# A change to a kernel

A Trainium2 kernel in Tile for eight cores. Each change is traced through the code before it is run; then its result is given, and at the end why.

## The inputs

From the reference program:

~~~python
D_MODEL = 1024
BATCH = 1
SEQ = 256
DEPTH = 1
DEC_BATCH = 1
DEC_SEQ = 2048
PAST_LEN = 512
GRID_W = 64
N_HEADS = 4
HEAD_DIM = 64
V_DIM = 2 * HEAD_DIM
ATTN_WIDTH = N_HEADS * V_DIM
QK_WIDTH = N_HEADS * 2 * HEAD_DIM
N_FOUR_GROUPS = 4
FOUR_GROUP = 128
FOUR_WIDTH = N_FOUR_GROUPS * FOUR_GROUP
PROJ_WIDTH = 2 * QK_WIDTH + ATTN_WIDTH + FOUR_WIDTH
MIX_WIDTH = ATTN_WIDTH + FOUR_WIDTH
D_FF = 4 * D_MODEL
ROPE_BASE = 10000.0
ROPE_AXIS_DIM = HEAD_DIM // 2
Q_BLOCK = 128
EPS = 1e-6
kernel_name = "hybrid_diffattn_fnet_prefix_dit_step"
_drawn_inputs = setup_float32
def setup_float32(seed: int = 0) -> dict:
    key = jax.random.key(0)
    ks = jax.random.split(key, 24)
    f32 = jnp.float32
    nrm = lambda k, shape, s: (jax.random.normal(k, shape, f32) * s)
    return {
        'x_prompt': nrm(ks[0], (BATCH, SEQ, D_MODEL), 1.0),
        'x_sample': nrm(ks[1], (DEC_BATCH, DEC_SEQ, D_MODEL), 1.0),
        'c': nrm(ks[2], (DEC_BATCH, D_MODEL), 1.0),
        'cache_k': nrm(ks[3], (DEC_BATCH, DEPTH, PAST_LEN, N_HEADS, 2, HEAD_DIM), 1.0),
        'cache_v': nrm(ks[4], (DEC_BATCH, DEPTH, PAST_LEN, N_HEADS, V_DIM), 1.0),
        'c_ctx': nrm(ks[5], (D_MODEL,), 1.0),
        'w_mod': nrm(ks[6], (DEPTH, D_MODEL, 6 * D_MODEL), 0.5 * D_MODEL ** -0.5),
        'b_mod': nrm(ks[7], (DEPTH, 6 * D_MODEL), 0.02),
        'norm1_g': 1.0 + nrm(ks[8], (DEPTH, D_MODEL), 0.02),
        'w_in': nrm(ks[9], (DEPTH, D_MODEL, PROJ_WIDTH), D_MODEL ** -0.5),
        'q_norm_g': 1.0 + nrm(ks[10], (DEPTH, HEAD_DIM), 0.02),
        'k_norm_g': 1.0 + nrm(ks[11], (DEPTH, HEAD_DIM), 0.02),
        'lambda_q1': nrm(ks[12], (DEPTH, HEAD_DIM), 0.1),
        'lambda_k1': nrm(ks[13], (DEPTH, HEAD_DIM), 0.1),
        'lambda_q2': nrm(ks[14], (DEPTH, HEAD_DIM), 0.1),
        'lambda_k2': nrm(ks[15], (DEPTH, HEAD_DIM), 0.1),
        'subln_g': 1.0 + nrm(ks[16], (DEPTH, V_DIM), 0.02),
        'w_four': nrm(ks[17], (DEPTH, N_FOUR_GROUPS, FOUR_GROUP, FOUR_GROUP), FOUR_GROUP ** -0.5),
        'w_out': nrm(ks[18], (DEPTH, MIX_WIDTH, D_MODEL), MIX_WIDTH ** -0.5),
        'norm2_g': 1.0 + nrm(ks[19], (DEPTH, D_MODEL), 0.02),
        'w1': nrm(ks[20], (DEPTH, D_MODEL, D_FF), D_MODEL ** -0.5),
        'w2': nrm(ks[21], (DEPTH, D_FF, D_MODEL), D_FF ** -0.5),
    }
def setup_float32(seed=0):
    import zlib
    import numpy as np
    out = dict(_drawn_inputs(seed))
    spreads = {}
    factors = {'cache_k': 4.783,
     'cache_v': 4.024,
     'norm1_g': 3.117,
     'q_norm_g': 8.0,
     'k_norm_g': 2.759,
     'lambda_q1': 8.0,
     'lambda_k1': 3.667,
     'lambda_q2': 64.0,
     'lambda_k2': 8.0,
     'subln_g': 23.943,
     'norm2_g': 6.17}
    for name, (base, spread) in spreads.items():
        noise = np.random.default_rng([zlib.crc32(name.encode()), seed]).standard_normal(out[name].shape)
        drawn = base * np.exp(spread * noise) if base else spread * noise
        out[name] = __import__('jax').numpy.asarray(drawn.astype(out[name].dtype))
    for name, factor in factors.items():
        out[name] = (out[name] * factor).astype(out[name].dtype)
    return out
def setup_inputs():
    return {k: jnp.asarray(v).astype(jnp.bfloat16) for k, v in setup_float32(0).items()}
~~~

## The kernel

This version passes the check below. Parts that the changes do not touch are left out, as marked.

~~~python
import math
import numpy as np
import ml_dtypes
from concourse import mybir
import concourse.bass as bass
from concourse.masks import make_identity
BF = mybir.dt.bfloat16
F32 = mybir.dt.float32
HF = mybir.dt.float16
ACTF = mybir.ActivationFunctionType
OP = mybir.AluOpType
AX = mybir.AxisListType
G8 = [list(range(8))]
EPS = 1e-6
LAM_INIT = 0.8 - 0.6 * math.exp(-0.3 * 0)
def input_shard_spec():
    hd = ("core_a", "core_b")
    al = ("core_a", "core_b", "hbm")
    return {
        "x_sample": (None, al, None),
        "cache_k": (None, None, None, hd, None, None),
        "cache_v": (None, None, None, hd, None),
        "w_four": (None, hd, None, None),
    }
def _tables():
# ... lines 26 to 42 left out
    N = 2048
# ... lines 44 to 68 left out
def kernel(tc, ins, outs):
# ... lines 70 to 82 left out
    with contextlib.ExitStack() as st:
        P = st.enter_context(tc.sbuf_pool(name="cst", bufs=1))
        W = st.enter_context(tc.sbuf_pool(name="wk", bufs=2))
        PS = st.enter_context(tc.psum_pool(name="ps", bufs=2))
        PA = st.enter_context(tc.psum_pool(name="pa", bufs=1))
# ... lines 88 to 91 left out
        KB = 1024
        W4 = {"pT": (0, 3), "ac": (6144, 2), "oo": (10304, 2), "to": (12352, 2), "sqo": (13376, 2), "on": (14400, 2), "rl": (10400, 2)}
        def R4T(shape, dt, name):
            off, bufs = W4[name]
            return R4.tile(shape, dt, name=name, tag=name, offset=off, bufs=bufs)
        place = {
# ... lines 98 to 105 left out
            "mixT": (R3, 9216), "bm": (R1, 80 * KB), "cr": (R1, 80 * KB + 1536), "vr": (R1, 80 * KB + 1792), "rope": (R2, 46 * KB), "snd_a": (R3, 13824), "rx_a": (R3, 13824 + 2048),
            "snd_c": (R3, 0), "rx_c": (R3, 2560), "x2T": (R3, 0),
        }
        place.update({"h2": (R4, 0), "sq2": (R4, 4640), "rb2": (R4, 9248), "sqf": (R4, 12704), "sqs": (R4, 13856)})
# ... lines 110 to 112 left out
        def T(shape, dt=BF, name=None):
            if name in place:
                pl, off = place[name]
                return pl.tile(shape, dt, name=name, tag=name, offset=off)
            return P.tile(shape, dt, name=name, tag=name)
        def tmp(shape, dt, name):
            off = {"sq": 0, "sqp": 53 * KB, "kn": 54 * KB, "t1": 56 * KB, "t2": 58 * KB, "qn": 54 * KB,
                   "sqh": 40 * KB, "lnh": 36 * KB, "rst": 32 * KB}[name]
            pl = R3 if name == "sq" else R1 if name in ("sqh", "lnh", "rst") else R2
            return pl.tile(shape, dt, name=name, tag=name, offset=off, bufs=1 if name == "sqp" else 2)
        PE_ = mybir.EngineType.PE
# ... lines 124 to 131 left out
        def rsqrt(out_ap, in_ap, inv_n):
            ln = W.tile([128, 288], F32, name="ln", tag="ln")
            n = in_ap.free_size()
            s.activation(ln[:, 0:n], in_ap, ACTF.Ln, scale=inv_n, bias=epsT[:])
            s.activation(out_ap, ln[:, 0:n], ACTF.Exp, scale=-0.5)
# ... lines 137 to 159 left out
        def load_sec(sec):
            dma(out=win[:, :, sec * 512:(sec + 1) * 512], in_=wind[:, :, sec * 512:(sec + 1) * 512])
# ... lines 162 to 175 left out
        v.memset(mb[:], 0.0)
        xT = T([128, 8, 288], BF, "xT")
        xpn = T([128, 1024], HF, "xpn")
        def transpose_rows(src, np_, dst, cp):
            pt = PS.tile([128, 1024], BF, name="tp", tag="tp", bufs=2)
            ptv_ = pt[:, 0:8 * np_].rearrange("p (k n) -> p k n", k=8)
            for k in range(8):
                t.transpose(ptv_[:, k, :], src[:, k * 128:(k + 1) * 128], ident[0:np_, 0:np_])
            cp(dst, ptv_)
        hT = T([128, 8, 256], HF, "hT")
        hpT = T([128, 8, 128], HF, "hpT")
        ALL_ = {PE_, mybir.EngineType.DVE, mybir.EngineType.Activation, mybir.EngineType.Pool, mybir.EngineType.SP}
        ms = tc.manual_schedule(engines=ALL_)
        ms.__enter__()
        for _ in range(8):
            wu = PS.tile([128, 2, 512], F32, name="sTw", tag="sT", bufs=2)
            t.matmul(wu[:, 0, :], lhsT=ones[:], rhs=ones[:].unsqueeze(1).to_broadcast([128, 4, 128]), start=True, stop=True)
        ptv = PS.tile([128, 1024], BF, name="tp", tag="tp", bufs=2)
# ... lines 194 to 197 left out
        s.activation(ev[:], ct[:], ACTF.Exp, scale=-1.0)
        v.tensor_scalar(ev[:], ev[:], 1.0, None, op0=OP.add)
        v.reciprocal(ev[:], ev[:])
        sil = T([128, 8, 2], BF, "sil")
        v.tensor_tensor(sil[:].rearrange("p k c -> p c k"), ct[:].rearrange("p (c k) -> p c k", c=2),
                        ev[:].rearrange("p (c k) -> p c k", c=2), op=OP.mult)
        def warm(n):
            for _ in range(n):
                wu = PS.tile([128, 2, 512], F32, name="sTw", tag="sT", bufs=2)
                t.matmul(wu[:, 0, :], lhsT=ones[:], rhs=ones[:].unsqueeze(1).to_broadcast([128, 4, 128]), start=True, stop=True)
# ... lines 208 to 213 left out
        ptx = PS.tile([128, 2, 512], F32, name="sTx", tag="sT", bufs=2)
# ... lines 215 to 218 left out
        pm = PS.tile([128, 512], F32, name="mm", tag="mm", bufs=2)
# ... lines 220 to 229 left out
        pth = [PS.tile([128, 1024], HF, name="tp", tag="tp", bufs=2) for _ in range(2)]
        ptn = [p_[:].rearrange("p (k n) -> p k n", k=4) for p_ in pth]
        for j in range(2):
            v.tensor_scalar(xn[:, j, :], xt[:, j, :], rsx[:, j:j + 1], None, op0=OP.mult)
            for k in range(8):
                t.transpose(ptn[k // 4][:, k % 4, j * 128:(j + 1) * 128], xn[:, j, k * 128:(k + 1) * 128], ident16[:])
        s.copy(xT[:, 0:4, 0:256], ptxv[:, 0:4, :])
        v.tensor_copy(xT[:, 4:8, 0:256], ptxv[:, 4:8, :])
        ptv = PS.tile([128, 512], F32, name="mm", tag="mm", bufs=2)
        ptv = ptv[:].bitcast(BF)
# ... lines 240 to 248 left out
        VE = T([128, 20, 130], BF, "VE")
# ... lines 250 to 285 left out
        modv = mods[:].rearrange("p r (j c) -> p (r j) c", c=2)
        modw = mods2[:].rearrange("p r (j c) -> p (r j) c", c=2)
        A1 = T([128, 8, 2], F32, "A1")
        A2 = T([128, 8, 2], F32, "A2")
        def scales(dst, mod, go):
            v.tensor_scalar(dst[:], mod, 1.0, None, op0=OP.add)
            v.tensor_tensor(dst[:], dst[:], vt[:, go:go + 8].unsqueeze(2).to_broadcast([128, 8, 2]), op=OP.mult)
        scales(A1, modv[:, 8:16, :], 0)
        for k in (0, 4, 1, 5, 2, 6, 3, 7):
# ... lines 295 to 297 left out
            else:
                v.tensor_scalar(hT[:, k, :], src, A1[:, k, 0:1], modv[:, k, 0:1], op0=OP.mult, op1=OP.add)
        snd_kq = T([128, 8, 384], HF, "snd_kq")
        rx_kq = T([128, 8, 384], HF, "rx_kq")
# ... lines 302 to 307 left out
        def h2v(ap):
            return ap.rearrange("p (h n) -> p h n", h=2)
        def qk_a(sec, hp, h):
            if h == 0:
                if sec == 1:
                    pk_ = PS.tile([128, 2, 512], F32, name="sTk", tag="sT", bufs=2)
                    pk_ = pk_[:, 0, :]
                else:
                    pk_ = PS.tile([128, 512], F32, name="mm", tag="mm", bufs=2)
# ... lines 317 to 327 left out
        def qk_b(sec, hp):
            ssb = PS.tile([128, 512], F32, name="tpr", tag="tp", bufs=2)
# ... lines 330 to 340 left out
        def qk_c(sec, hp):
            kn, t1 = qk_st[sec, hp]
            pr = PS.tile([128, 512], F32, name="tpr", tag="tp", bufs=2)
# ... lines 344 to 346 left out
            if sec == 1:
                ko_ = kqv[:, 2 * hp:2 * hp + 2, 0, 0:256]
                v.tensor_tensor(ko_, h2v(t1[:]), h2v(t2[:]), op=OP.add)
                g.tensor_copy(kqv[:, 2 * hp:2 * hp + 2, 1, 0:256], ko_)
            else:
                v.tensor_tensor(kqv[:, 2 * hp:2 * hp + 2, :, 256:384],
                                t1[:].rearrange("p (h x n) -> p h x n", h=2, x=2),
                                t2[:].rearrange("p (h x n) -> p h x n", h=2, x=2), op=OP.add)
        vf_ps = {}
        def vf(sec, dst, par, ks=range(8)):
            if ks[0] == 0:
                if sec == 2:
                    pp = PS.tile([128, 2, 512], F32, name="sTv", tag="sT", bufs=2)
                    pp = pp[:, 0, :]
                else:
                    pp = PS.tile([128, 512], F32, name="mm", tag="mm", bufs=2)
# ... lines 363 to 372 left out
        def send(sb, rb_, stream, kw):
            with tc.collective(stream=stream, replica_groups=G8, shared_outs=[rb_], sems=1) as cc:
                (r0,) = cc.sems
                cc.remote_dma_broadcast_einops(rb_, sb, remote_sem=r0, **kw)
                cc.wait_inc(r0, 16, acquire=[rb_])
        A2A = dict(rearrange="R p S f -> S p R f")
        AG = dict(repeat="R p f -> S p R f")
# ... lines 380 to 389 left out
        def prompt_proj():
            pp = PS.tile([128, 512], F32, name="tpr", tag="tp", bufs=2)
# ... lines 392 to 397 left out
            ss = W.tile([128, 8], F32, name="ssh", tag="ssh")
            v.reduce_sum(ss[:, 0:4], sq_[:], axis=AX.X)
            rs = W.tile([128, 8], F32, name="rsh", tag="rsh")
# ... lines 401 to 406 left out
        def prompt_rx():
            g.tensor_copy(VEp[:, 0, 0:128], snd_kv[:, 128:256])
            g.tensor_copy(fpr[:, 0, :], snd_kv[:, 256:384])
            other = rx_kv[:, bass.ds(head * 2 + 1 - half, 1), :].squeeze(1)
            g.tensor_copy(qkp[:, 1, 128:256], other[:, 384:512].bitcast(HF))
            g.tensor_copy(VEp[:, 1, 0:128], other[:, 128:256])
            g.tensor_copy(fpr[:, 1, :], other[:, 256:384])
        def prompt_tr():
            pt = PS.tile([128, 1024], HF, name="tp", tag="tp", bufs=2)
            for j in range(2):
                t.transpose(pt[:, j * 128:(j + 1) * 128], qkp[:, j, 128:256], ident16[:])
            t.transpose(pt[:, 256:384], qkp[:, 0, 0:128], ident16[:])
            v.tensor_copy(KTp[:].rearrange("p a b -> p (a b)"), pt[:, 0:256])
            v.tensor_copy(QTp[:], pt[:, 256:384])
# ... lines 421 to 427 left out
        def max_unit(qsel, ch, outs_):
            w = ch[0].free_size()
            for m in range(2):
                sp = PS.tile([128, 512], F32, name="tpr", tag="tp", bufs=2)
                t.matmul(sp[:, 0:w], lhsT=qsel[m], rhs=ch[m], start=True, stop=True)
                v.reduce_max(outs_[m], sp[:, 0:w], axis=AX.X)
        def put_max(mx, nqt, row):
            v.tensor_scalar(mb[:, 0:nqt, :].rearrange("p q (a b) -> p q a b", a=2)[:, :, :, 0], mx, -1.0, None, op0=OP.mult)
            tpm = PS.tile([128, 1024], HF, name="tp", tag="tp", bufs=2)
            for qt in range(nqt):
                t.transpose(tpm[0:64, qt * 128:(qt + 1) * 128], mb[:, qt, :], ident16[:])
            for m in range(2):
                v.tensor_copy(row[0:1, m, 0:nqt * 128], tpm[32 * m:32 * m + 1, 0:nqt * 128])
        def scores(q, nqt, K, k0, row=None, bias=None):
            wq = nqt * 128
            sT = PS.tile([128, 2, 2, 256], F32, name="sT", tag="sT", bufs=2)
# ... lines 444 to 455 left out
        def weigh(acc, pT, nqt, Vx, k0, nkt):
            for i in range(2):
                kt = k0 + i
                for m in range(2):
                    for qt in range(nqt):
                        t.matmul(acc[qt][:, m * 129:(m + 1) * 129], lhsT=pT[:, m, i, qt * 128:(qt + 1) * 128],
                                 rhs=Vx[:, kt, 0:129], start=(kt == 0 and m == 0), stop=(kt == nkt - 1),
                                 skip_group_check=True)
        def finish(acc, nqt, dests, st_, last=False):
# ... lines 465 to 471 left out
            rz = W.tile([128, 2, 2], F32, name="rz", tag="rz")
            zz = [a.rearrange("p (m e) -> p m e", m=2)[:, :, 128] for a in ac]
            oo = R4T([128, 2, 128], F32, "oo")
            sso = W.tile([128, 2], F32, name="sso", tag="sso")
            rso = W.tile([128, 2], F32, name="rso", tag="rso")
# ... lines 477 to 487 left out
            for qt in range(nqt):
                if st_ is not None:
                    zle = W.tile([128, 2], F32, name="zle", tag="zle")
                    v.tensor_scalar(zle[:], zz[qt], 1e36, None, op0=OP.is_le)
                    v.scalar_tensor_tensor(st_[:, qt, 0:2], zz[qt], 1e-30, zle[:], op0=OP.is_ge, op1=OP.mult)
                v.scalar_tensor_tensor(oo[:, qt, :], ac[qt][:, 0:128], rz[:, qt, 0:1], tos[qt][:], op0=OP.mult, op1=OP.add)
            def squares():
                for qt in range(nqt):
                    sqo = R4T([128, 128], F32, "sqo")
                    s.activation(sqo[:], oo[:, qt, :], ACTF.Square, accum_out=sso[:, qt:qt + 1])
            def scale():
                if st_ is not None:
                    v.tensor_scalar(st_[:, :, 2], sso[:, 0:nqt], 3e38, None, op0=OP.is_le)
                    if last:
                        flag()
                rsqrt(rso[:, 0:nqt], sso[:, 0:nqt], 1.0 / 128)
                for qt in range(nqt):
                    v.tensor_scalar(on[:, qt, :], oo[:, qt, :], rso[:, qt:qt + 1], None, op0=OP.mult)
            def tail():
                po = PS.tile([128, 1024], BF, name="tp", tag="tp", bufs=2)
                for qt in range(nqt):
                    t.transpose(po[:, qt * 128:(qt + 1) * 128], on[:, qt, :], ident[:])
                for qt in range(nqt):
                    d, shp = dests[qt]
                    src = po[:, qt * 128:(qt + 1) * 128]
                    if shp:
                        src = src.rearrange("p (o i) -> p o i", o=shp)
                    v.tensor_scalar(d, src, sub[:], None, op0=OP.mult)
# ... lines 516 to 545 left out
        pt = PS.tile([128, 1024], BF, name="tp", tag="tp", bufs=2)
# ... lines 547 to 555 left out
        pt2 = PS.tile([128, 512], F32, name="tpr", tag="tp", bufs=2)
        t.matmul(pt2[:, 0:2], lhsT=mmean[:], rhs=mxb[:], start=True, stop=True)
        v.reduce_sum(shift[:], pt2[:, 0:2], axis=AX.X)
        pth = PS.tile([128, 1024], HF, name="tp", tag="tp", bufs=2)
        for k in range(8):
            t.transpose(pth[:, k * 128:(k + 1) * 128], xpn[:, k * 128:(k + 1) * 128], ident16[:])
        for k in range(8):
            v.tensor_scalar(hpT[:, k, :], pth[:, k * 128:(k + 1) * 128], A1[:, k, 1:2], modv[:, k, 1:2], op0=OP.mult, op1=OP.add)
        vf(3, snd_f, 1, range(0, 3))
        lp = T([128, 2, 64], F32, "lp")
# ... lines 566 to 572 left out
        g.tensor_scalar(sub[:], vt[:, 16:17], 1.0 - LAM_INIT, None, op0=OP.mult)
        def consts_b():
            v.reduce_sum(ls[:], lp[:], axis=AX.X)
            s.activation(ls[:], ls[:], ACTF.Exp)
            v.tensor_tensor(nlam[:], ls[:, 1:2], ls[:, 0:1], op=OP.subtract)
            v.tensor_scalar(nlam[:], nlam[:], -LAM_INIT, None, op0=OP.add)
        gm = T([128, 4, 128], BF, "gm")
        v.memset(VE[:, :, 128:129], 1.0)
        v.memset(VEp[:, :, 128:129], 1.0)
        gt = T([1, 1], BF, "gt")
        chunks = [[KTc[m * 64:(m + 1) * 64, :] for m in range(2)]]
        for j in range(4):
            chunks.append([rx_kq[m * 64:(m + 1) * 64, 2 * j:2 * j + 2, 0:256] for m in range(2)])
        mxf = T([128, 2, 2, 5], F32, "mxf")
        mxr = T([128, 2, 2], F32, "mxr")
        rowq = T([1, 2, 256], HF, "rowq")
        rowp = T([1, 2, 128], HF, "rowp")
        def qsel(b, qt):
            return [rx_kq[m * 64:(m + 1) * 64, 2 * b + qt, 256:384] for m in range(2)]
        def qblk(b):
            return [rx_kq[m * 64:(m + 1) * 64, 2 * b:2 * b + 2, 256:384] for m in range(2)]
        def ktile(m, kt):
            if kt < 4:
                return KTc[m * 64:(m + 1) * 64, kt * 128:(kt + 1) * 128]
            r, j = divmod(kt - 4, 2)
            return rx_kq[m * 64:(m + 1) * 64, r, j * 128:(j + 1) * 128]
        v.tensor_copy(VE[:, 4:20, 0:128], rx_v[:].rearrange("p r (a e) -> p (r a) e", a=2))
        hold = {}
        def m2(j):
            pp = PS.tile([128, 512], F32, name="tpr", tag="tp", bufs=2)
            for k in range(8):
                t.matmul(pp[:, 0:2], lhsT=wm2[:, k, j * 128:(j + 1) * 128], rhs=sil[:, k, :], start=(k == 0), stop=False)
            t.matmul(pp[:, 0:2], lhsT=bm[0:1, 256 + j * 128:256 + (j + 1) * 128], rhs=ones[0:1, 0:2], start=False, stop=True)
            v.tensor_copy(modl2[:, 2 * j:2 * j + 2], pp[:, 0:2])
            if j == 3:
                send(modl2[:], mods2[:], "m2", AG)
        def f_ch():
            pg = PS.tile([128, 512], F32, name="tpr", tag="tp", bufs=2)
            for j in range(2):
                t.matmul(pg[:, j * 128:(j + 1) * 128], lhsT=dch[:, j, :], rhs=wf[:], start=True, stop=True)
            for j in range(4):
                v.tensor_scalar(gm[:, j, :], pg[:, (j // 2) * 128:(j // 2 + 1) * 128], 1.0 if j % 2 == 0 else -1.0, None, op0=OP.mult)
        def f_out():
            vf(3, snd_f, 1, range(3, 8))
            send(snd_f[:], rx_f[:], "f", A2A)
        uvp = T([128, 256], BF, "uvp")
        mxp = T([128, 1, 2], F32, "mxp")
        feo = T([128, 2, 4, 2, 128], BF, "feo")
        eo = [T([128, 2, 2, 256], BF, f"eo{p}") for p in range(2)]
        pst_ = {}
        def f_p1():
            pf = PS.tile([128, 512], F32, name="tpr", tag="tp", bufs=2)
            for j in range(2):
                t.matmul(pf[:, 0:256], lhsT=fpr[:, j, :], rhs=dftp[:, j, :], start=(j == 0), stop=(j == 1))
            v.tensor_copy(uvp[:], pf[:, 0:256])
        def f_p2():
            pf2 = PS.tile([128, 512], F32, name="tpr", tag="tp", bufs=2)
            t.matmul(pf2[:, 0:128], lhsT=gm[:, 0, :], rhs=uvp[:, 0:128], start=True, stop=False)
            t.matmul(pf2[:, 0:128], lhsT=gm[:, 3, :], rhs=uvp[:, 128:256], start=False, stop=True)
            v.tensor_copy(snd_c[:, :, 144:160], pf2[:, 0:128].rearrange("p (o i) -> p o i", o=8))
        def f_eo():
            rfv = rx_f[:].rearrange("p r (a e) -> p r a e", a=2)
            v.tensor_tensor(feo[:, 0], rfv[:, 0:4], rfv[:, 4:8], op=OP.add)
            v.tensor_tensor(feo[:, 1], rfv[:, 0:4], rfv[:, 4:8], op=OP.subtract)
            v.tensor_copy(gt[:], feo[0:1, 1, 0, 0, 0:1])
        def f_n(p, e):
            pe = PS.tile([128, 512], F32, name="tpr", tag="tp", bufs=2)
            for c in range(4):
                t.matmul(pe[:], lhsT=feo[:, p, c, e, :], rhs=dft[:, p, e, c, :], start=(c == 0), stop=(c == 3))
            v.tensor_copy(eo[p][:, e].rearrange("p a b -> p (a b)"), pe[:])
        def f_mix(p):
            py = PS.tile([128, 512], F32, name="tpr", tag="tp", bufs=2)
            for lh in range(2):
                oc, os_ = (0, 3) if lh == 0 else (1, 2)
                o = py[:, lh * 256:(lh + 1) * 256]
                t.matmul(o, lhsT=gm[:, 0, :], rhs=eo[p][:, 0, 0, :], start=True, stop=False)
                t.matmul(o, lhsT=gm[:, 3, :], rhs=eo[p][:, 0, 1, :], start=False, stop=False)
                t.matmul(o, lhsT=gm[:, oc, :], rhs=eo[p][:, 1, 0, :], start=False, stop=False)
                t.matmul(o, lhsT=gm[:, os_, :], rhs=eo[p][:, 1, 1, :], start=False, stop=True)
            v.tensor_copy(snd_c[:, :, p * 64:(p + 1) * 64], py[:].rearrange("p (r i) -> p r i", r=8))
        def p_s():
            max_unit([QTp[m * 64:(m + 1) * 64, :] for m in range(2)],
                     [KTp[m * 64:(m + 1) * 64].rearrange("p a b -> p (a b)") for m in range(2)],
                     [mxp[:, 0, m:m + 1] for m in range(2)])
        def p_put():
            put_max(mxp[:], 1, rowp)
        def p_sc():
            pst_["p"] = scores([QTp[m * 64:(m + 1) * 64, :] for m in range(2)], 1,
                               lambda m, kt: KTp[m * 64:(m + 1) * 64, kt, :], 0, row=rowp)
        def p_av():
            acc = [PS.tile([128, 512], F32, name="tpr", tag="tp", bufs=2)]
            weigh(acc, pst_["p"], 1, VEp, 0, 2)
            pst_["q"], pst_["m"], pst_["t"] = finish(acc, 1, [(snd_c[:, :, 128:144], 8)], None)
        def xo_t():
            transpose_rows(xo[:, :], 32, xT[:, :, 256:288], v.tensor_copy)
        def p_t():
            pst_["t"]()
        def p_q():
            pst_["q"]()
        def p_m():
            pst_["m"]()
        def c_send():
            send(snd_c[:], rx_c[:], "c", A2A)
        def attend(st_, before, fill, mid, post):
            steps = [(b, k0) for b in range(4) for k0 in range(0, 20, 2)]
            todo = {}
            for at, f in fill:
                todo.setdefault(at, []).append(f)
            acc, prev = None, []
            def back(b, k0, pT, at):
                nonlocal acc
                if k0 == 0:
                    acc = [PS.tile([128, 512], F32, name="mm", tag="mm", bufs=2) for _ in range(2)]
                weigh(acc, pT, 2, VE, k0, 20)
                if k0 == 18:
                    end = b == 3
                    sq_, md, tl = finish(acc, 2, [(snd_a[:, 2 * b + qt, :], 0) for qt in range(2)],
                                         st_[:, 2 * b:2 * b + 2, :], end)
                    if not end:
                        todo.setdefault(at + 2, []).append(sq_)
                        todo.setdefault(at + 3, []).append(md)
                        todo.setdefault(at + 5, []).append(tl)
                    else:
                        sq_()
                        for f in mid:
                            f()
                        md()
                        for f in post:
                            f()
                        tl()
            for at, (b, k0) in enumerate(steps):
                pT = scores(qblk(b), 2, ktile, k0, bias=shift[:])
                for f in before.get(at, []):
                    f()
                if len(prev) == 2:
                    back(*prev.pop(0), at)
                for f in todo.get(at, []):
                    f()
                prev.append((b, k0, pT))
            for p_ in prev:
                back(*p_, 40)
        def fallback():
            with tc.For_i(0, 8, 2) as i:
                qb = W.tile([128, 2, 128], HF, name="qb", tag="qb", bufs=1)
                v.tensor_copy(qb[:], rx_kq[:, bass.ds(i, 2), 256:384])
                for qt in range(2):
                    q1 = [qb[m * 64:(m + 1) * 64, qt, :] for m in range(2)]
                    for j in range(5):
                        max_unit(q1, chunks[j], [mxf[:, qt, m, j:j + 1] for m in range(2)])
                v.reduce_max(mxr[:], mxf[:], axis=AX.X)
                put_max(mxr[:], 2, rowq)
                q2 = [qb[m * 64:(m + 1) * 64, :, :] for m in range(2)]
                oT, zT = [PS.tile([128, 512], F32, name="mm", tag="mm", bufs=2) for _ in range(2)]
                for k0 in range(0, 20, 2):
                    pT = scores(q2, 2, ktile, k0, row=rowq)
                    for j in range(2):
                        kw = dict(start=(k0 + j == 0), stop=(k0 + j == 19))
                        t.matmul(oT[:], lhsT=VE[:, k0 + j, 0:128], rhs=pT[:, :, j, :], **kw)
                        t.matmul(zT[:], lhsT=ones[:], rhs=pT[:, :, j, :], **kw)
                ac = R4T([128, 2, 258], F32, "ac")
                av = ac[:, :, 0:256]
                v.reciprocal(av, zT[:].rearrange("p (m n) -> p m n", m=2))
                v.tensor_tensor(av, av, oT[:].rearrange("p (m n) -> p m n", m=2), op=OP.mult)
                ob = R4T([128, 2, 128], F32, "oo")
                o_ = ob[:].rearrange("p a b -> p (a b)")
                v.scalar_tensor_tensor(o_, av[:, 1, :], nlam[:], av[:, 0, :], op0=OP.mult, op1=OP.add)
                on = R4T([128, 2, 128], BF, "on")
                n_ = on[:].rearrange("p a b -> p (a b)")
                s.activation(n_, o_, ACTF.Square)
                pst = PS.tile([128, 512], F32, name="tpr", tag="tp", bufs=2)
                t.matmul(pst[:, 0:256], lhsT=ones[:], rhs=n_, start=True, stop=True)
                rf = R4T([128, 2, 258], F32, "ac")
                rsqrt(rf[:, 0, 0:256], pst[:, 0:256], 1.0 / 128)
                v.scalar_tensor_tensor(snd_a[:, bass.ds(i, 2), :].rearrange("p a b -> p (a b)"), o_, sub[:], rf[:, 0, 0:256],
                                       op0=OP.mult, op1=OP.mult)
        stat = T([128, 8, 3], F32, "stat")
        oki = T([1, 1], mybir.dt.int32, "oki")
        def flag():
            okb = T([128, 1], BF, "okb")
            v.tensor_reduce(okb[:], stat[:], axis=AX.XY, op=OP.min)
            pk = PS.tile([128, 512], F32, name="mm", tag="mm", bufs=2)
            t.matmul(pk[0:1, 0:1], lhsT=okb[:], rhs=ones[:, 0:1], start=True, stop=True)
            v.tensor_copy(oki[:], pk[0:1, 0:1])
        def kv_send():
            send(snd_kv[:], rx_kv[:], "kv", AG)
        wo = T([128, 8, 1024], BF, "wo")
        W1 = [T([128, 8, 512], BF, f"w1_{j}") for j in range(8)]
        def load_w1(j, gate):
            g.tensor_copy(W1[j][0:1, 0, 0:1], gate)
            dma(out=W1[j][:], in_=ins["w1"][0].rearrange("(k p) n -> p k n", p=128)[:, :, j * 512:(j + 1) * 512])
        def load_early():
            for j in (4, 5):
                load_w1(j, snd_f[0:1, 0, 0:1])
        def load_late():
            for k0 in (4, 0):
                g.tensor_copy(wo[0:1, k0, 0:1], gt[:])
                dma(out=wo[:, k0:k0 + 4, :], in_=ins["w_out"][0].rearrange("(k p) n -> p k n", p=128)[:, k0:k0 + 4, :])
            for j in (0, 1, 2, 3, 6, 7):
                load_w1(j, gt[:])
        mixT = T([128, 8, 288], BF, "mixT")
        mg = T([128, 8, 2], F32, "mg")
        x2T = T([128, 8, 288], F32, "x2T")
        COLS = ((0, 256, 0), (256, 288, 1))
        def mix_f():
            scales(A2, modw[:, 16:24, :], 8)
            rcv = rx_c[:].rearrange("p (h x) f -> p h x f", x=2)
            for par in range(2):
                v.tensor_copy(mixT[:, 4:8, par * 128:(par + 1) * 128].rearrange("p h (x i) -> p h x i", x=2),
                              rcv[:, :, :, par * 64:(par + 1) * 64])
            for j in range(2):
                v.tensor_copy(mixT[:, 4 * j:4 * j + 4, 256:288].rearrange("p h (x i) -> p h x i", x=2),
                              rcv[:, :, :, 128 + 16 * j:144 + 16 * j])
        def wo_mm(dm, pw, k0):
            for k in range(k0, k0 + 4):
                t.matmul(pw, lhsT=wo[:, k, dm * 128:(dm + 1) * 128], rhs=mixT[:, k, :], start=(k == k0), stop=(k == k0 + 3))
        def wo_ev(dm, pw, base):
            for (a0, a1, c) in COLS:
                v.scalar_tensor_tensor(x2T[:, dm, a0:a1], pw[:, a0:a1], mg[:, dm, c:c + 1], base[:, dm, a0:a1],
                                       op0=OP.mult, op1=OP.add)
        wop = {}
        def wo_fm(dm):
            if dm < 4:
                pw = PS.tile([128, 512], F32, name="tpr", tag="mm" if dm < 2 else "tp", bufs=2)
                wop[dm] = pw[:, 0:288]
            else:
                if dm % 2 == 0:
                    wop["s"] = PS.tile([128, 2, 512], F32, name="sTo", tag="sT", bufs=2)
                wop[dm] = wop["s"][:, dm % 2, 0:288]
            wo_mm(dm, wop[dm], 4)
        def wo_fl():
            wo_fm(3)
            for dm in (6, 7):
                for (a0, a1, c) in COLS:
                    s.activation(x2T[:, dm, a0:a1], wop[dm][:, a0:a1], ACTF.Copy, scale=modw[:, dm, c:c + 1])
        def wo_fv(dms):
            for dm in dms:
                wo_ev(dm, wop[dm], xT)
        ko = outs[2].rearrange("a b (x i) h m d -> i (a b h) x (m d)", x=2)
        vo = outs[3].rearrange("a b (x i) h e -> i (a b h) x e", x=2)
        rxk = rx_kv[:].rearrange("p (h x) f -> p h x f", x=2)
        W2 = []
        def load_w2(j):
            dma(out=W2[j][:], in_=ins["w2"][0].rearrange("(k p) n -> p k n", p=128)[:, 4 * j:4 * j + 4, :])
        def late_dma():
            for j in range(2):
                W2.append(T([128, 4, 1024], BF, f"w2_{j}"))
                g.tensor_copy(W2[j][0:1, 0, 0:1], snd_c[0:1, 0, 0:1])
                load_w2(j)
            for hd in range(4):
                dma(out=ko[:, hd], in_=rxk[:, hd, :, 0:128])
                dma(out=vo[:, hd], in_=rxk[:, hd, :, 128:256])
        fill = [(2, f_ch), (2, load_early), (3, consts_b), (4, prompt_proj), (5, kv_send), (7, f_eo), (7, xo_t),
                (7, prompt_rx), (8, load_late), (9, lambda: f_n(0, 0)), (10, lambda: f_n(0, 1)), (12, prompt_tr),
                (12, lambda: f_n(1, 0)), (13, lambda: f_n(1, 1)), (14, p_s), (16, p_put), (17, p_sc), (16, lambda: f_mix(0)),
                (18, p_av), (18, lambda: f_mix(1)), (20, p_q), (19, f_p1), (22, p_m), (20, f_p2),
                (24, p_t), (24, c_send), (25, late_dma), (34, mix_f)]
        fill += [(at, lambda j=j: m2(j)) for j, at in enumerate((2, 3, 5, 6))]
        attend(stat, {1: [f_out]}, fill, [lambda dm=dm: wo_fm(dm) for dm in range(4, 8)], [wo_fl])
        v.tensor_copy(mg[:], modw[:, 0:8, :])
        ms.__exit__(None, None, None)
        nok = nc.values_load(oki[0:1, 0:1], min_val=0, max_val=128)
        with tc.If(nok < 128):
            fallback()
        send(snd_a[:], rx_a[:], "a", A2A)
        ms = tc.manual_schedule(engines=ALL_)
        ms.__enter__()
        h2 = T([128, 8, 290], BF, "h2")
        sq2 = T([128, 8, 288], BF, "sq2")
        wo_fv((4, 5, 3))
        for dm in range(3):
            wo_fm(dm)
        wo_fv((0, 1, 2))
        v.tensor_copy(h2[:, :, 288:290], modw[:, 8:16, :])
        W2 += [T([128, 4, 1024], BF, f"w2_{j}") for j in range(2, 8)]
        po_ = {}
        sTs = [PS.tile([128, 2, 512], F32, name="sTo", tag="sT", bufs=2) for _ in range(2)]
        for i, dm in enumerate((0, 2, 5, 7)):
            po_[dm] = sTs[i % 2][:, i // 2, 0:288]
        for dm, tg in ((1, "tp"), (3, "mm"), (4, "tp"), (6, "mm")):
            q_ = PS.tile([128, 512], F32, name="po", tag=tg, bufs=2)
            po_[dm] = q_[:, 0:288]
        v.tensor_copy(mixT[:, 0:4, 0:256], rx_a[:].rearrange("p (h x) i -> p h (x i)", x=2))
        for j in range(2, 8):
            g.tensor_copy(W2[j][0:1, 0, 0:1], mixT[0:1, 0, 0:1])
            load_w2(j)
        g.tensor_tensor(x2T[:, 6:8, :], x2T[:, 6:8, :], xT[:, 6:8, :], op=OP.add)
        for dm in range(8):
            wo_mm(dm, po_[dm], 0)
            wo_ev(dm, po_[dm], x2T)
            s.activation(h2[:, dm, 0:256], x2T[:, dm, 0:256], ACTF.Copy, scale=A2[:, dm, 0:1])
            s.activation(h2[:, dm, 256:288], x2T[:, dm, 256:288], ACTF.Copy, scale=A2[:, dm, 1:2])
            if dm % 2:
                g.tensor_tensor(sq2[:, dm // 2, :], x2T[:, dm // 2, :], x2T[:, dm // 2, :], op=OP.mult)
        for dm in range(4, 8):
            s.activation(sq2[:, dm, :], x2T[:, dm, :], ACTF.Square)
        hid = T([128, 32, 288], BF, "hid")
        rb2 = T([128, 288], F32, "rb2")
        def w1_tile(f):
            if f == 4:
                pp = PS.tile([128, 2, 512], F32, name="sTm", tag="sT", bufs=2)
                return pp[:, 0, :]
            pp = PS.tile([128, 512], F32, name="mlp", tag="mm" if f % 2 else "tp", bufs=2)
            return pp[:]
        def w1_k(f, pp, k):
            t.matmul(pp[:, 0:290], lhsT=W1[f // 4][:, k, (f % 4) * 128:(f % 4 + 1) * 128], rhs=h2[:, k, :],
                     start=(k == 0), stop=(k == 7))
        def w1_mm(f):
            pp = w1_tile(f)
            for k in range(8):
                w1_k(f, pp, k)
            return pp
        def w1_ev(f, pp):
            bi = W.tile([128, 2], F32, name="bi", tag="bi")
            v.tensor_copy(bi[:], pp[:, 288:290])
            rl = R4T([128, 288], F32, "rl")
            v.tensor_tensor(rl[:], pp[:, 0:288], rb2[:], op=OP.mult)
            for (a0, a1, c) in ((0, 256, 0), (256, 288, 1)):
                v.tensor_scalar(rl[:, a0:a1], rl[:, a0:a1], bi[:, c:c + 1], 0.0, op0=OP.add, op1=OP.max)
            s.activation(hid[:, f, :], rl[:], ACTF.Square)
        first = [w1_tile(f) for f in range(4)]
        for f in range(3):
            for k in range(7):
                w1_k(f, first[f], k)
        for f in range(3):
            w1_k(f, first[f], 7)
        pst = PS.tile([128, 512], F32, name="rs2", tag="sT", bufs=2)
        for k in range(8):
            t.matmul(pst[:, 0:288], lhsT=ones[:], rhs=sq2[:, k, :], start=(k == 0), stop=(k == 7))
        rsqrt(rb2[:], pst[:, 0:288], 1.0 / 1024)
        for k in range(8):
            w1_k(3, first[3], k)
        first.append(w1_mm(4))
        for f in range(32):
            w1_ev(f, first[f] if f < 5 else pp)
            if 4 <= f < 31:
                pp = w1_mm(f + 1)
        ysl = T([128, 512], BF, "ysl")
        o0 = outs[0][0].rearrange("(h o i) d -> h i o d", h=2, o=8)
        o1 = outs[1][0].rearrange("(r i a) d -> i r a d", r=8, a=2)
        def w2_mm(dm, a0, a1, tag, pp=None, ks=range(32)):
            if pp is None:
                pp = PS.tile([128, 512], F32, name="mlp", tag=tag, bufs=2)
            for k in ks:
                t.matmul(pp[:, 0:a1 - a0], lhsT=W2[k // 4][:, k % 4, dm * 128:(dm + 1) * 128], rhs=hid[:, k, a0:a1],
                         start=(k == 0), stop=(k == 31))
            return pp
        def w2_ev(pp, dm, a0, a1, dst):
            yT = W.tile([128, 288], BF, name="yT", tag="yT")
            for (b0, b1, c) in ((a0, min(a1, 256), 0), (max(a0, 256), a1, 1)):
                if b0 < b1:
                    v.scalar_tensor_tensor(yT[:, b0:b1], pp[:, b0 - a0:b1 - a0], modw[:, 24 + dm, c:c + 1], x2T[:, dm, b0:b1],
                                           op0=OP.mult, op1=OP.add)
            po = PS.tile([128, 1024], BF, name="sTy", tag="sT", bufs=2)
            n = 0
            for b0 in range(a0, min(a1, 256), 128):
                t.transpose(po[:, n * 128:(n + 1) * 128], yT[:, b0:b0 + 128], ident[:])
                n += 1
            p0 = 32 * (dm // 2)
            if a1 > 256:
                t.transpose(po[p0:p0 + 32, 256:384], yT[:, 256:288], ident[:])
            if n:
                v.tensor_copy(dst, po[:, 0:n * 128].rearrange("p (a n) -> p a n", a=n))
            if a1 > 256:
                c0 = 256 + dm % 2 * 128
                s.copy(ysl[p0:p0 + 32, c0:c0 + 128], po[p0:p0 + 32, 256:384])
        hold_ = []
        def job(dm, a0, a1, dst, then=None):
            tag = "mm" if len(hold_) % 2 else "tp"
            pp = w2_mm(dm, a0, a1, tag, ks=range(8))
            if hold_ and hold_[-1] is not None:
                hold_[-1]()
            w2_mm(dm, a0, a1, tag, pp, range(8, 32))
            def done():
                w2_ev(pp, dm, a0, a1, dst)
                if then is not None:
                    then()
            hold_.append(done)
        def out_q(q, ys):
            ry = R1.tile([128, 8, 512], BF, name=f"ry{q}", tag=f"ry{q}", offset=8 * KB * q)
            send(ys[:].rearrange("p a n -> p (a n)"), ry[:], f"y{q}", AG)
            ryv = ry[:].rearrange("p r (a n) -> p r a n", a=2)
            for a in range(2):
                dma(out=o1[:, :, a, q * 256:(q + 1) * 256], in_=ryv[:, :, a, :])
        def out_h(q, a, ys, off):
            w = ys.free_size()
            ry = R1.tile([128, 8, w], BF, name=f"rz{q}{a}", tag=f"rz{q}{a}", offset=off)
            send(ys[:], ry[:], f"z{q}{a}", AG)
            dma(out=o1[:, :, a, q * 256:(q + 1) * 256], in_=ry[:, :, 0:256])
            if w > 256:
                for gr in range(4):
                    for hh in range(2):
                        p0 = 32 * gr + 16 * hh
                        dma(out=o0[hh][:, :, gr * 256:(gr + 1) * 256], in_=ry[p0:p0 + 16, :, 256:512])
        for q in range(2):
            ys = W.tile([128, 2, 256], BF, name="ys", tag="ys")
            for d2 in range(2):
                job(2 * q + d2, 0, 288, ys[:, :, d2 * 128:(d2 + 1) * 128], (lambda q=q, ys=ys: out_q(q, ys)) if d2 else None)
        for q, a, off in ((2, 1, 40), (2, 0, 16), (3, 1, 24), (3, 0, 44)):
            if (q, a) == (2, 0):
                yz = ysl
                for d2 in range(2):
                    job(6 + d2, 256, 288, None)
            else:
                yz = R1.tile([128, 256], BF, name="yz", tag="yz", offset=36 * KB, bufs=3)
            a0, a1 = (0, 128) if a == 0 else (128, 288 if q == 2 else 256)
            for d2 in range(2):
                job(2 * q + d2, a0, a1, yz[:, d2 * 128:(d2 + 1) * 128].unsqueeze(1),
                    (lambda q=q, a=a, yz=yz, off=off: out_h(q, a, yz, off * KB)) if d2 else None)
        hold_[-1]()
        ms.__exit__(None, None, None)
~~~

## The check

Each version is built for the chip and then run in the instruction-level simulator with its race detector on. The run must end, and the outputs must be finite and agree with the reference within bounds. A version can fail by a data race, a semaphore race, a deadlock, NaN or inf, wrong values, a read of memory that it has not written, or a refusal by the build. The simulator fills memory that was never written with NaN and refuses most reads of bytes that still belong to an earlier tile. Tile gives a tile its slot at its first write; tiles of one tag take their slots in the order in which the code first writes them, while other ready work may be reordered; a deadlock over slots is found when the kernel is built. The race detector takes semaphore waits and drains, with what follows from them, as order. Queue order serves between TensorE's matmuls and transposes, except in the row-tile case below; on another engine it does not order a compute instruction's write after an earlier compute instruction's read, whatever the distance. It also counts as data races, when nothing orders them, two engines on one PSUM bank and 32-partition quadrant, reads included; two matmuls from different row tiles of one tiling mode into one bank and quadrant; and two Pool instructions in which different Q7 cores both read or both write the same 16 partitions, the cores being counted from each operand's start partition. A wait on an engine's compute instruction covers its earlier compute instructions. Most reads of SBUF or PSUM bytes last written under another tensor's name are refused, padding included.

## Change 1, to the kernel above

~~~diff
--- before.py
+++ after.py
@@ -770,7 +770,6 @@
             for j in (0, 1, 2, 3, 6, 7):
                 load_w1(j, gt[:])
         mixT = T([128, 8, 288], BF, "mixT")
-        mg = T([128, 8, 2], F32, "mg")
         x2T = T([128, 8, 288], F32, "x2T")
         COLS = ((0, 256, 0), (256, 288, 1))
         def mix_f():
@@ -787,7 +786,7 @@
                 t.matmul(pw, lhsT=wo[:, k, dm * 128:(dm + 1) * 128], rhs=mixT[:, k, :], start=(k == k0), stop=(k == k0 + 3))
         def wo_ev(dm, pw, base):
             for (a0, a1, c) in COLS:
-                v.scalar_tensor_tensor(x2T[:, dm, a0:a1], pw[:, a0:a1], mg[:, dm, c:c + 1], base[:, dm, a0:a1],
+                v.scalar_tensor_tensor(x2T[:, dm, a0:a1], pw[:, a0:a1], modw[:, dm, c:c + 1], base[:, dm, a0:a1],
                                        op0=OP.mult, op1=OP.add)
         wop = {}
         def wo_fm(dm):
@@ -801,7 +800,7 @@
             wo_mm(dm, wop[dm], 4)
         def wo_fl():
             wo_fm(3)
-            for dm in (6, 7):
+            for dm in (4, 5, 6, 7, 3):
                 for (a0, a1, c) in COLS:
                     s.activation(x2T[:, dm, a0:a1], wop[dm][:, a0:a1], ACTF.Copy, scale=modw[:, dm, c:c + 1])
         def wo_fv(dms):
@@ -828,7 +827,6 @@
                 (24, p_t), (24, c_send), (25, late_dma), (34, mix_f)]
         fill += [(at, lambda j=j: m2(j)) for j, at in enumerate((2, 3, 5, 6))]
         attend(stat, {1: [f_out]}, fill, [lambda dm=dm: wo_fm(dm) for dm in range(4, 8)], [wo_fl])
-        v.tensor_copy(mg[:], modw[:, 0:8, :])
         ms.__exit__(None, None, None)
         nok = nc.values_load(oki[0:1, 0:1], min_val=0, max_val=128)
         with tc.If(nok < 128):
@@ -838,7 +836,6 @@
         ms.__enter__()
         h2 = T([128, 8, 290], BF, "h2")
         sq2 = T([128, 8, 288], BF, "sq2")
-        wo_fv((4, 5, 3))
         for dm in range(3):
             wo_fm(dm)
         wo_fv((0, 1, 2))
@@ -855,7 +852,8 @@
         for j in range(2, 8):
             g.tensor_copy(W2[j][0:1, 0, 0:1], mixT[0:1, 0, 0:1])
             load_w2(j)
-        g.tensor_tensor(x2T[:, 6:8, :], x2T[:, 6:8, :], xT[:, 6:8, :], op=OP.add)
+        for dm in range(3, 8):
+            g.tensor_tensor(x2T[:, dm, :], x2T[:, dm, :], xT[:, dm, :], op=OP.add)
         for dm in range(8):
             wo_mm(dm, po_[dm], 0)
             wo_ev(dm, po_[dm], x2T)
~~~

### Trace

1. The hunks, in diff order:
 - The tile `mg` [128,8,2] F32 is no longer made.
 - `wo_ev` takes its per-partition scalar from `modw[:, dm, c:c + 1]`.
 - `wo_fl` drains PSUM results for dm 4,5,6,7,3 instead of 6,7, writing x2T (R3, offset 0).
 - The DVE copy into `mg` is removed.
 - `wo_fv((4, 5, 3))` after the conditional is removed.
 - One Pool add over x2T[6:8] becomes five adds, dm 3..7. No tag, shape or semaphore is added.

2. Does any reader of `mg` remain? The printed readers were `wo_ev` and its defining copy, and both are changed. `modw` is `mods2` viewed as "p (r j) c". `m2` fills 8 columns per core, so j is 4 and r*j is 32, and rows 0..7 match the removed `modw[:, 0:8, :]`. Same values.

3. Is `modw` legal as a DVE scalar? It is a [128,1] slice at partition 0. The Trainium skill's VectorE page says a [P,1] scalar is read at its own dtype and converted. `w2_ev` also passes `modw[:, 24 + dm, c:c + 1]` to the same instruction. All SBUF inputs start in quadrant 0, so the cross-quadrant case does not arise.

4. Does the removed copy take away a needed wait? `mods2` arrives through `send(modl2[:], mods2[:], "m2", AG)` with acquire. DVE reads it in `scales(A2, modw[:, 16:24, :], 8)` inside `mix_f`, and Tile tracks each later read. Nothing else rode on the copy.

5. Is each wop tile complete when ACT reads it? `mid` runs `wo_fm` for 4..7: tile one holds 4 and 5 in its two banks, tile two holds 6 and 7. `wop["s"]` is replaced at dm 6, but wop[4] and wop[5] keep their own views. Each group runs k=4..7 with start at 4 and stop at 7, covering columns 0:288. `wo_fm(3)` precedes the loop and fills wop[3] in a tp slot. The reads of 0:256 and 256:288 stay within written columns.

6. Bank conflicts: ACT may read banks of 4 and 5 while PE writes wop[3]. That is a tp tile, another bank. DVE in `tl()` reads `po`, the other tp slot. Two live tiles never share a bank, so this closes.

7. x2T's bytes: one dm is 288*4 = 1152 bytes. dm 3 covers 3456..4608 and dm 4 covers 4608..5760. snd_c holds 0..2560 and rx_c 2560..5120, if both are 8*160 BF. The old early writes, dm 6 and 7, began at 6912, clear of both. Could ACT now overwrite rx_c before it is read? rx_c's printed reader is `mix_f` at step 34, and snd_c's last readers are `c_send` at 24 and `late_dma` at 25, all earlier in the code. x2T is a Tile tile, so its first write (now dm 4, formerly dm 6) waits for release of the overlapped tiles, and the other ACT writes follow on the same queue behind that wait. DVE's first write, dm 0, is ordered by the same allocation, with DVE itself having read rx_c.

8. Slots: wop[4], wop[5] and wop[3] used to stay in PSUM across the `tc.If`; ACT now frees them before it. In the second part, `wo_fm(0..2)`, `sTs` and the po tiles ask for the same tags in the same order, with earlier releases. `finish` is partly left out, but its calls do not move.

9. Arithmetic for dm 3..5: formerly pw*mg + xT in one DVE instruction; now ACT writes pw*modw in fp32 and Pool adds xT. dm 0..2 still get xT through `wo_fv((0, 1, 2))`, and the adds cover exactly 3..7. No dm gets xT twice or misses it. xT columns 256:288 come from `xo_t` at step 7.

10. New waits: `wo_ev(3, po_[3], x2T)` now waits for the Pool add, which queues behind the W2 gates. Those gates wait on slot releases and on mixT[0:1,0,0:1], written by the earlier rx_a copy. All eight po tiles have their own PSUM places (4 in sT, 2 tp, 2 mm), so PE needs none of the loop's `wo_ev(dm, po_[dm], x2T)` for them. Every wait points backwards in the code; no cycle forms.

11. Pool hazards: the five adds touch disjoint dm ranges, each operand starting at partition 0, so a given Q7 core keeps its own 16 partitions. SBUF only, no PSUM operand. `sq2` for dm//2 = 3 reads x2T[3] after `wo_ev(3)`, tracked by Tile.

12. Forecast: no fault stands. The riskiest new access is ACT's write of x2T[3] and x2T[4] over rx_c's bytes; `mix_f`, placed at `(34, mix_f)`, reads rx_c before, and x2T's slot waits on that release. A pass is expected.

Verdict before the run: it passes the check (chance of passing: 92 in 100).

### Result

The version passed the check.

## Why change 1 passed

A near version deadlocked:

~~~text
concourse.bass_interp.DeadlockException: Deadlock detected!
Tile tpr_1723 (needed by I-1708, BassTileConditionalBlock from kernel.py::834) is waiting for a slot of tag 'tp' of pool 'ps' (bufs=2); only 1 of that tag's slots is held (by tpr_1678), but this control-flow block can't start until as many are free as its body uses.
If the tiles on a line above must be live at the same time, raise bufs= for their tag or give some of them another tag.
Core 0, ins I-1940, InstRemoteDMABroadcastHostgenTriggerAnt from kernel.py::376 deadlocked waiting for instruction I-1935, InstTensorScalarPtr from kernel.py::746 to complete in instruction I-1940
[cut]
~~~

From that version to this one:

~~~diff
--- before.py
+++ after.py
@@ -771,5 +771,4 @@
                 load_w1(j, gt[:])
         mixT = T([128, 8, 288], BF, "mixT")
-        mg = T([128, 8, 2], F32, "mg")
         x2T = T([128, 8, 288], F32, "x2T")
         COLS = ((0, 256, 0), (256, 288, 1))
@@ -788,5 +787,5 @@
         def wo_ev(dm, pw, base):
             for (a0, a1, c) in COLS:
-                v.scalar_tensor_tensor(x2T[:, dm, a0:a1], pw[:, a0:a1], mg[:, dm, c:c + 1], base[:, dm, a0:a1],
+                v.scalar_tensor_tensor(x2T[:, dm, a0:a1], pw[:, a0:a1], modw[:, dm, c:c + 1], base[:, dm, a0:a1],
                                        op0=OP.mult, op1=OP.add)
         wop = {}
@@ -802,5 +801,5 @@
         def wo_fl():
             wo_fm(3)
-            for dm in (6, 7):
+            for dm in (4, 5, 6, 7, 3):
                 for (a0, a1, c) in COLS:
                     s.activation(x2T[:, dm, a0:a1], wop[dm][:, a0:a1], ACTF.Copy, scale=modw[:, dm, c:c + 1])
@@ -829,10 +828,8 @@
         fill += [(at, lambda j=j: m2(j)) for j, at in enumerate((2, 3, 5, 6))]
         attend(stat, {1: [f_out]}, fill, [lambda dm=dm: wo_fm(dm) for dm in range(4, 8)], [wo_fl])
-        v.tensor_copy(mg[:], modw[:, 0:8, :])
         ms.__exit__(None, None, None)
         nok = nc.values_load(oki[0:1, 0:1], min_val=0, max_val=128)
         with tc.If(nok < 128):
             fallback()
-            v.tensor_copy(mg[:], modw[:, 0:8, :])
         send(snd_a[:], rx_a[:], "a", A2A)
         ms = tc.manual_schedule(engines=ALL_)
@@ -840,5 +837,4 @@
         h2 = T([128, 8, 290], BF, "h2")
         sq2 = T([128, 8, 288], BF, "sq2")
-        wo_fv((4, 5, 3))
         for dm in range(3):
             wo_fm(dm)
@@ -857,5 +853,6 @@
             g.tensor_copy(W2[j][0:1, 0, 0:1], mixT[0:1, 0, 0:1])
             load_w2(j)
-        g.tensor_tensor(x2T[:, 6:8, :], x2T[:, 6:8, :], xT[:, 6:8, :], op=OP.add)
+        for dm in range(3, 8):
+            g.tensor_tensor(x2T[:, dm, :], x2T[:, dm, :], xT[:, dm, :], op=OP.add)
         for dm in range(8):
             wo_mm(dm, po_[dm], 0)
~~~

The riskiest place is `tc.If(nok < 128)`. By the message, such a block cannot start until as many slots of a tag are free as its body uses. `fallback()` takes tag `tp` (bufs=2) in `max_unit`, `put_max` and `pst`, and one held slot is too many.

`wo_fl` fills wop[3] in a `tp` slot before the block. Here `for dm in (4, 5, 6, 7, 3)` has ACT read it out at once, with scale `modw`, which depends on nothing inside the block, so the slot is released first.

The near version drained only 6 and 7 there. wop[3] waited for `wo_fv((4, 5, 3))`, whose `wo_ev` read `mg`; and `v.tensor_copy(mg[:], modw[:, 0:8, :])` stood inside the block too. So wop[3] (likely tpr_1678) waited for the block, and the block waited for its slot. The send I-1940 then waits for I-1935, likely the `snd_a` write in `fallback()`.

The kernel before the change also had `wo_fv((4, 5, 3))` after the block, but wrote `mg` only before it. That reader depended on nothing in the block and could be scheduled ahead of it. The near version's deadlock was found at build, so no program existed.

The trace in hindsight. The forecast was right. Step 8 decided it with "ACT now frees them before it", but missed the message's rule that the block needs its slots free beforehand.

Step 8 is false in "used to stay in PSUM across the `tc.If`": the kernel before the change passed, and with wop[3]'s `tp` slot held the block could not have started, so wop[3] was released before it. Step 12 named x2T over rx_c as riskiest; the near run points to the slot at the block.

Step 2 counts the copy into `mg` among its readers, but that copy was its writer; the only printed reader was `wo_ev`, so the conclusion stands. The numbers 1152, 6912 and 32 hold on recount. Step 7's snd_c and rx_c sizes rest on unprinted shapes, marked "if". The pass settles the simulator's doubts over x2T's overlap and the removed copy, not the chip's.

To carry over. When a PSUM tile is filled before a Tile conditional block and drained after it in code, check that the drain depends on nothing written inside the block, and count the slots of that tag that the block's body needs.
